# A change to a kernel

A Trainium2 kernel in raw Bass. Each change is traced through the code before it is run; then its result is given, and at the end why.

## The inputs

From the reference program:

~~~python
D_MODEL = 1024
BATCH = 1
SEQ = 512
DEPTH = 1
CTX_LEN = 256
GRID_W = 64
CHUNK = 64
EPS = 1e-6
GLA_HEADS = 4
GLA_DK = 64
GLA_DV = 128
GLA_INNER = GLA_HEADS * GLA_DV
GLA_RANK = 16
GLA_GATE_NORM = 16.0
SSD_HEADS = 8
SSD_P = 64
SSD_N = 64
SSD_GROUPS = 2
SSD_INNER = SSD_HEADS * SSD_P
SSD_CONV_DIM = SSD_INNER + 2 * SSD_GROUPS * SSD_N
CONV_K = 3
D_MIX = GLA_INNER + SSD_INNER
D_FF = -(-8 * D_MODEL // (3 * 256)) * 256
PROJ_SIZES = (GLA_HEADS * GLA_DK, GLA_HEADS * GLA_DK, GLA_INNER, GLA_INNER, 2 * GLA_RANK,
              SSD_INNER, SSD_CONV_DIM, 2 * SSD_HEADS)
D_IN_PROJ = sum(PROJ_SIZES)
PROJ_SPLITS = tuple(int(s) for s in np.cumsum(PROJ_SIZES)[:-1])
DEPTH_2 = 2
N_BRANCH = 4
BRANCH_WIDTH = 256
HEAD_DIM = 64
N_HEADS = BRANCH_WIDTH // HEAD_DIM
MLA_Q_RANK = 256
MLA_KV_RANK = 128
MLA_NOPE_DIM = 64
MLA_ROPE_DIM = 32
MLA_V_DIM = BRANCH_WIDTH // N_HEADS
ROPE_BASE = 10000.0
CONV_CH = BRANCH_WIDTH
CONV_WIDTH = 31
FORGET_BIAS_INIT = 3.0
TOP_K = 2
def setup_inputs(seed=0):
    out = dict(first_inputs(seed))
    for name, value in second_inputs(seed + 1).items():
        if name != "x":
            out[name + "_2"] = value
    return out
def setup_inputs(seed=0):
    import zlib
    import numpy as np
    out = dict(_drawn_inputs(seed))
    spreads = {}
    factors = {'conv_b': 4.02,
     'gla_bg_f': 2.769,
     'gla_bg_b': 2.969,
     'b_gate_2': 8.0,
     'b_forget_2': 56.232,
     'mla_q_norm_2': 8.0,
     'mla_kv_norm_2': 8.0,
     'conv_b_2': 6.546,
     'conv_ln_g_2': 7.291,
     'conv_ln_b_2': 8.0,
     'b_router_group_2': 4.623,
     'b_router_expert_2': 6.121}
    for name, (base, spread) in spreads.items():
        noise = np.random.default_rng([zlib.crc32(name.encode()), seed]).standard_normal(out[name].shape)
        drawn = base * np.exp(spread * noise) if base else spread * noise
        out[name] = jnp.asarray(drawn.astype(out[name].dtype))
    for name, factor in factors.items():
        out[name] = (out[name] * factor).astype(out[name].dtype)
    return out
~~~

## The kernel

This version passes the check below. Parts that the changes do not touch are left out, as marked.

~~~python
from contextlib import ExitStack, contextmanager
import concourse.bass as bass
from concourse import mybir
F32 = mybir.dt.float32
I32 = mybir.dt.int32
U32 = mybir.dt.uint32
ALU = mybir.AluOpType
ACT = mybir.ActivationFunctionType
AX = mybir.AxisListType
P = 128
D = 1024
KD = D // P
LAT, CTX = 512, 256
LT, CT = LAT // P, CTX // P
NT = LT + CT
HB = 512
# ... lines 17 to 23 left out
FT = FF // P
ROWS, GW = LAT // 64, 64
CONV_T = 6
C_Q, C_V, C_R, C_LR, C_Z, C_X, C_DT = 0, 512, 1024, 1536, 1568, 2080, 2848
LAYERS = 2
EPS_B = 1e-5
ALPHA = (2.0 * LAYERS) ** 0.25
H2 = 4
MD = 96
RD = 16
ARENA = 25000
# ... lines 35 to 46 stand in the diff
            return ctx.enter_context(nc.sbuf_tensor(name, shape, dt))
# ... lines 48 to 54 stand in the diff
                spare = [s for n, s in block_sems.items() if n not in taken] if table is layer_sems else []
                if spare:
                    n = next(n for n in block_sems if n not in taken)
                    taken.add(n)
                    table[name] = block_sems[n]
                else:
                    table[name] = ctx.enter_context(nc.semaphore(name if table is not layer_sems else "layer_" + name))
            return table[name]
        taken = set()
        @contextmanager
        def in_layer(engine):
# ... lines 66 to 69 left out
        ps = ctx.enter_context(nc.psum_tensor("banks", [P, 8, HB], F32))
        x_res = sb("x_res", [P, LT, D])
        hT = sb("hT", [P, KD, LAT + CTX])
        ring = sb("ring", [P, SLOTS, KD, HB])
        arena = sb("arena", [P, ARENA])
        ident = sb("ident", [P, P])
        u_le = sb("u_le", [P, P])
        u_ge = sb("u_ge", [P, P])
        u_lt = sb("u_lt", [P, P])
        n_ge = sb("n_ge", [P, P])
        ones = sb("ones", [P, P])
        nones = sb("nones", [P, P])
        causal = sb("causal", [P, P])
        eps_a = sb("eps_a", [P, 1])
        eps_b = sb("eps_b", [P, 1])
        one_c = sb("one_c", [P, 1])
        half_pi = sb("half_pi", [P, 1])
        cols = sb("cols", [P, 96 + 22 + 54])
# ... lines 88 to 103 left out
        def rendezvous(eng, name):
            passed[name] = passed.get(name, 0) + 1
            eng.drain().then_inc(S("stage_done"), 1)
            eng.wait_ge(S("stage_done"), 4 * passed[name])
        def mm(out, pairs):
            pairs = list(pairs)
            for i, (l, r) in enumerate(pairs):
                last = nc.tensor.matmul(out, l, r, start=(i == 0), stop=(i == len(pairs) - 1))
            return last
# ... lines 113 to 120 left out
        def slot(n):
            return ring[:, n % SLOTS, :, :]
        def load(sp, n, it, halves):
            sp.wait_ge(S("chunk_free"), n + 1 + SLOTS * it)
            for dst, src in halves:
                sp.dma_start(dst, src).then_inc(S(f"chunk_in{n % SLOTS}"), 16)
        def landed(pe, n, it):
            pe.wait_ge(S(f"chunk_in{n % SLOTS}"), 32 * (n // SLOTS + 1) + 32 * it)
# ... lines 129 to 133 left out
        def A(at, *shape):
            return cut(at, *shape)[0]
# ... lines 136 to 220 left out
        def mod_act(act):
            act.dma_start(mod_tmp[0:8, :], t["c"][0].rearrange("(k p) -> k p", p=P)).then_inc(S("cond_in"), 16)
            act.dma_start(mod_tmp[8:16, :], t["c_ctx"].rearrange("(k p) -> k p", p=P)).then_inc(S("cond_in"), 16)
            act.dma_start(mod_bias[0:2, :], t["b_mod"].broadcast_to([2, 6 * D])).then_inc(S("small_in"), 16)
# ... lines 225 to 233 left out
            nc.scalar.activation(c_silu, ps[:, 5, 0:16].rearrange("p (r k) -> p k r", r=2), ACT.Silu).then_inc(S("cond_silu"), 1)
            act.wait_ge(S("mod_free"), SLOTS + 12)
            act.dma_start(mod_tmp[0:96, :], mod_row[0:2, :].rearrange("r (k p) -> r k p", p=P)).then_inc(S("mod_turned"), 16)
        def mod_pe(pe):
            pe.sem_inc(S("chunk_free"), SLOTS)
            pe.wait_ge(S("cond_in"), 32)
            nc.tensor.transpose(ps[:, 5, 0:16], mod_tmp[0:16, :], ident[0:16, 0:16]).then_inc(S("cond_acc"), 1)
            pe.wait_ge(S("cond_silu"), 1)
            pe.sem_inc(S("mod_acc"), 1)
            for it, u in rounds(pe, 12, SLOTS):
                landed(pe, N_MOD + u, it)
                pe.wait_ge(S("mod_free"), it * SLOTS + u + 1)
                mm(ps[0:2, u, :], [(c_silu[:, k, :], slot(N_MOD + u)[:, k, :]) for k in range(KD)]).then_inc(S("mod_acc"), 1)
                pe.drain().then_inc(S("chunk_free"), 1)
# ... lines 248 to 251 left out
            nc.tensor.transpose(ps[:, 4, 96:192], mod_tmp[0:96, :], ident[0:96, 0:96]).then_inc(S("cols_acc"), 1)
# ... lines 253 to 257 left out
        def mod_dve(dve):
            V = nc.vector
            dve.wait_ge(S("small_in"), 7 * 16)
            dve.sem_inc(S("mod_free"), SLOTS)
            for it, u in rounds(dve, 12, SLOTS):
                dve.wait_ge(S("mod_acc"), it * SLOTS + u + 2)
                at = bass.ds(it * (SLOTS * HB) + u * HB, HB)
                V.tensor_tensor(mod_row[0:2, at], ps[0:2, u, :], mod_bias[0:2, at], ALU.add).then_inc(S("mod_free"), 1)
# ... lines 266 to 274 left out
            for r, chunk, g in ((0, 1, 0), (1, 1, 0), (0, 4, 8)):
                at = 48 * r + 8 * chunk
# ... lines 277 to 280 left out
        def rms_act(act, name, rows, junk):
# ... lines 282 to 285 left out
            nc.scalar.activation(stat[:, 8:8 + n], stat[:, 0:n], ACT.Sqrt, bias=eps_a[:, :], scale=1.0 / D).then_inc(S(name + "_rms"), 1)
        def rms_dve(dve, name, rows, dst):
# ... lines 288 to 292 left out
            for i, row in enumerate(rows):
                V.tensor_scalar(dst[:, i, :], row, stat[:, 16 + i:17 + i], None, ALU.mult).then_inc(S(name + "_hat"), 1)
        def turn_pe(pe, name, src, tiles, need, bank0=0, nk=KD):
# ... lines 296 to 337 left out
        def proj_pe(pe):
# ... lines 339 to 343 left out
            for c, i, c0, w in row_jobs:
                if c != chunk:
                    if chunk >= 0:
                        pe.drain().then_inc(S("chunk_free"), 1)
                    landed(pe, N_IN + c, 0)
                    chunk = c
                mm(ps[:, bank(), 0:w], [(hT[:, k, tok_of(i)], slot(N_IN + c)[:, k, c0:c0 + w]) for k in range(KD)]).then_inc(S("proj_acc"), 1)
                g += 1
            for c, k0, w in col_jobs:
                if c != chunk:
                    pe.drain().then_inc(S("chunk_free"), 1)
# ... lines 355 to 431 left out
        def proj_dve(dve):
# ... lines 433 to 458 left out
            for k in range(CONV_T):
                lat = xbc[:, k, 0:LAT].rearrange("p (a b) -> p a b", b=GW)
                ctxl = xbc[:, k, LAT:LAT + CTX]
                for n, (dy, dx) in enumerate(pairs):
                    wcol = convw_c[:, 6 * (3 * dy + dx) + k:6 * (3 * dy + dx) + k + 1]
                    src = img[:, k, dy:dy + ROWS, dx:dx + GW]
# ... lines 465 to 469 left out
                for dx in range(3):
                    wcol = convw_c[:, 6 * (3 + dx) + k:6 * (3 + dx) + k + 1]
                    src = line[:, k, dx:dx + CTX]
# ... lines 473 to 596 left out
        def ssd_pe(pe):
            m = 0
            for n, (d, i) in enumerate(SCAN):
# ... lines 600 to 606 left out
                mm(ps[:, 2, 8:16], [(ones[:, :], a)]).then_inc(S("ssd_cum"), 1)
                pe.wait_ge(S("ssd_xw"), n + 1)
                mm(ps[:, 5, :], [(xb_tok[:, i, 512:640], s_xw)]).then_inc(S("ssd_bx"), 1)
# ... lines 610 to 735 left out
        def out_pe(pe):
            turn_pe(pe, "o_turn", o_mix, LT, "merged")
            pe.wait_ge(S("o_turn_free"), KD)
            for j in range(2):
# ... lines 740 to 746 left out
                pe.drain().then_inc(S("chunk_free"), 1)
# ... lines 748 to 766 left out
        def up_sp(sp):
            for it, u in rounds(sp, UP, SLOTS):
                n = N_GU + u if not isinstance(it, int) else N_GU + it * SLOTS + u
                r = it if not isinstance(it, int) else 0
                at = bass.ds(it * (SLOTS * 256) + u * 256, 256)
                load(sp, n, r, [(slot(n)[:, :, 256 * h:256 * (h + 1)], t[w][0][:, at].rearrange("(k p) n -> p k n", p=P))
                                for h, w in enumerate(("w_gate", "w_up"))])
        def up_pe(pe):
            pe.wait_ge(S("ffn_turn_free"), KD)
            for it, u in rounds(pe, UP, SLOTS):
# ... lines 777 to 779 left out
                for f in range(2):
                    b = 4 * (u % 2) + 2 * f
                    pe.wait_ge(S("ffn_free"), it * (2 * SLOTS) + 2 * u + f + 1)
                    mm(ps[:, b, :], [(slot(n)[:, k, P * f:P * (f + 1)], hT[:, k, 0:LAT]) for k in range(KD)])
                    mm(ps[:, b + 1, :], [(slot(n)[:, k, 256 + P * f:256 + P * (f + 1)], hT[:, k, 0:LAT]) for k in range(KD)]).then_inc(S("ffn_acc"), 1)
                pe.drain().then_inc(S("chunk_free"), 1)
        def up_act(act):
            for it, u in rounds(act, UP, SLOTS):
                for f in range(2):
# ... lines 789 to 791 left out
                    nc.scalar.activation(ffn_sil[:, f, :], ps[:, 4 * (u % 2) + 2 * f, :], ACT.Silu).then_inc(S("ffn_silu"), 1)
        def up_dve(dve):
            dve.sem_inc(S("ffn_free"), 4)
            for it, u in rounds(dve, UP, SLOTS):
                for f in range(2):
                    g = it * (2 * SLOTS) + 2 * u + f
                    dve.wait_ge(S("ffn_silu"), g + 1)
                    dst = hid[:, bass.ds(g, 1), :].rearrange("p a b -> p (a b)") if not isinstance(it, int) else hid[:, g, :]
                    nc.vector.tensor_tensor(dst, ffn_sil[:, f, :], ps[:, 4 * (u % 2) + 2 * f + 1, :], ALU.mult).then_inc(S("ffn_free"), 1)
        def down_rows(n):
            return ring[:, n % SLOTS, 0:4, :].rearrange("p (f h) n -> p f (h n)", f=2)
# ... lines 803 to 806 left out
        def down_pe(pe):
            for j in range(UP):
# ... lines 809 to 815 left out
                pe.drain().then_inc(S("chunk_free"), 1)
# ... lines 817 to 856 left out
        w_br = A(6144, 4, 2, D)
        merged = A(14336, KD, LAT)
        gate_s = A(18432, 2, LAT)
        gate_t = A(19456, 2, LAT)
        w_rt = A(6144, KD, 36)
# ... lines 862 to 865 left out
        gix = A(6676, LT * 8).bitcast(U32).rearrange("p (a b) -> p a b", a=LT)
        emx = A(6708, LT, 8)
        eix = A(6740, LT * 8).bitcast(U32).rearrange("p (a b) -> p a b", a=LT)
# ... lines 869 to 876 left out
        oh = A(6988, 2, LT, NE)
        ohs = A(7244, LT, NE)
        rank = A(7372, LT, NE)
        cnt = A(7500, NE)
        over_n = A(7532, NE)
        over_end = A(7564, NE)
        over_at = A(7596, NE)
        rt_t = A(7628, 2 * LT, NE)
        r_ = A(7884, 2 * LT)
        o_ = A(7892, 2 * LT)
        q_ = A(7900, 2 * LT)
        b_ = A(7908, 2 * LT)
# ... lines 889 to 909 stand in the diff
        ang = A(272, 3, LT, RD)
        f_bias = sb("f_bias", [P, H2])
        f_log = sb("f_log", [P, LT, H2])
        f_tmp = sb("f_tmp", [P, LT, H2])
# ... lines 914 to 922 stand in the diff
        def rope_pool(pool):
            g = nc.gpsimd
# ... lines 925 to 934 stand in the diff
            nc.scalar.activation(ang[:, 1, :, :], ang[:, 0, :, :], ACT.Abs)
            act.drain()
            nc.scalar.activation(rope[:, 0, :, :], ang[:, 1, :, :], ACT.Sin, scale=-1.0, bias=half_pi[:, :])
        def rope_pe(pe):
            pe.wait_ge(S("pos_float"), 1)
            nc.tensor.transpose(ps[:, 0, 0:LT], pos_f[:, :], ident[0:LT, 0:LT]).then_inc(S("pos_acc"), 1)
        def rope_dve(dve):
            V = nc.vector
            dve.wait_ge(S("pos_in"), 16)
            V.tensor_copy(pos_f[:, :], pos_i[:, :]).then_inc(S("pos_float"), 1)
            dve.wait_ge(S("pos_acc"), 1)
# ... lines 946 to 961 left out
        def at_layer(name, lay):
            return t[name][bass.ds(lay, 1)]
        def layer_consts_act(act, lay):
            rows = [(0, "mla_q_norm_2", 2), (2, "mla_kv_norm_2", 1), (3, "b_gate_2", 32), (97, "conv_b_2", 2),
# ... lines 966 to 981 left out
        def mla_pe(pe, R):
            pe.wait_ge(S("rows_in"), 7 * 16)
            nc.tensor.transpose(ps[:, 7, 0:103], rows_tmp[0:103, :], ident[0:103, 0:103]).then_inc(S("c2_acc"), 1)
            pe.sem_inc(S("x_ready"), LT)
            turn_pe(pe, "x_turn", x_res, LT, "x_ready")
            pe.wait_ge(S("x_turn_free"), KD)
            landed(pe, N_Z0, R)
            for i in range(LT):
                mm(ps[:, 2 + i, 0:420], [(hT[:, k, tok_of(i)], slot(N_Z0)[:, k, 0:420]) for k in range(KD)]).then_inc(S("z0_acc"), 1)
            pe.drain().then_inc(S("chunk_free"), 1)
# ... lines 992 to 994 left out
            for i in range(LT):
                mm(ps[:, 2 + i, 0:384], [(cq_t[:, k, tok_of(i)], slot(N_UQ)[:, k, 0:384]) for k in range(2)]).then_inc(S("uq_acc"), 1)
            for i in range(LT):
                pe.wait_ge(S("uq_free"), i + 1)
                mm(ps[:, 2 + i, :], [(ckv_t[:, tok_of(i)], slot(N_UQ)[:, 2, :])]).then_inc(S("uq_acc"), 1)
            pe.drain().then_inc(S("chunk_free"), 1)
            pe.wait_ge(S("roped"), 1)
            for g in range(2 * H2):
                src = (q_raw, k_raw)[g % 2]
# ... lines 1004 to 1009 left out
        def mla_act(act):
# ... lines 1011 to 1029 left out
            def scaled(k, t0, w, src):
                dst = cq_t[:, k, :] if k < 2 else ckv_t
# ... lines 1032 to 1034 left out
            for i in range(LT):
                act.wait_ge(S("uq_acc"), i + 1)
                A_(q_raw[:, i, :, :], ps[:, 2 + i, 0:384].rearrange("p (h d) -> p h d", h=H2), ACT.Copy).then_inc(S("uq_free"), 1)
# ... lines 1038 to 1044 left out
            for g in range(2 * H2):
                act.wait_ge(S("mqk_acc"), g + 1)
                A_((mq_t, mk_t)[g % 2][0:MD, g // 2, :], ps[0:MD, 6 + g % 2, :], ACT.Copy).then_inc(S("mqk_free"), 1)
# ... lines 1048 to 1102 left out
        def soft_pe(pe, nm, q, k, v, p, pt, row=None):
            def scores(u):
# ... lines 1105 to 1112 left out
                nc.tensor.matmul(ps[:, u % 2, w - P:w], ident[:, :], causal[:, :], start=False, stop=True).then_inc(S(nm + "_acc"), 1)
# ... lines 1114 to 1133 left out
        def soft_act(act, nm, p, pt, scale, branch):
            def turned(u):
# ... lines 1136 to 1139 left out
                nc.scalar.activation(pt[h % 2][:, 0:i + 1, tok_of(i)], ps[:, 2 + u % 2, 0:(i + 1) * P].rearrange("p (a b) -> p a b", b=P),
                                     ACT.Copy).then_inc(S(nm + "_ptc"), 1)
# ... lines 1142 to 1168 left out
        def pj_pe(pe, R):
# ... lines 1170 to 1174 left out
            for n, tiles in ((N_SB, (0, 1, 2, 3)), (N_VV, None), (N_CV, (2, 3, 0, 1)), (N_FX, (0, 1, 2, 3))):
                landed(pe, n, R)
                for j in tiles or range(LT):
# ... lines 1178 to 1182 left out
                    mm(ps[:, bank(), :], pairs).then_inc(S("pj_acc"), 1)
                    g += 1
                pe.drain().then_inc(S("chunk_free"), 1)
# ... lines 1186 to 1250 left out
        def conv_pe(pe):
            pe.wait_ge(S("cv_full"), 1)
            mm(ps[:, 0, :], [(ones[:, :], c_acc[:, k, :]) for k in range(2)]).then_inc(S("cv_mean"), 1)
            pe.wait_ge(S("cv_sq"), 1)
            mm(ps[:, 1, :], [(ones[:, :], c_sq[:, k, :]) for k in range(2)]).then_inc(S("cv_var"), 1)
# ... lines 1256 to 1360 left out
        def gate_pe(pe, R):
            pe.wait_ge(S("wbr_in"), 4 * 16)
            for j in range(8):
                br, half = divmod(j, 2)
                landed(pe, N_GT + j, R)
                for d in range(4):
# ... lines 1367 to 1371 left out
                    mm(ps[:, 4 + g % 4, :], [(w_br[:, br, k, c0:c0 + P], yT[:, br, k, :]) for k in range(2)]).then_inc(S("gt_acc"), 1)
                pe.drain().then_inc(S("chunk_free"), 1)
            pe.wait_ge(S("gt_free"), 32)
            for j in range(2):
                landed(pe, N_WO + j, R)
                for i in range(LT):
                    mm(ps[:, 2 * i + j, :], [(merged[:, k, tok_of(i)], slot(N_WO + j)[:, k, :]) for k in range(KD)]).then_inc(S("wo_acc"), 1)
                pe.drain().then_inc(S("chunk_free"), 1)
# ... lines 1380 to 1390 left out
        def gate_dve(dve):
            V = nc.vector
            for g in range(32):
                j, d = divmod(g, 4)
                dst = merged[:, 4 * (j % 2) + d, :]
# ... lines 1396 to 1409 left out
        def ln_load(act, lay, which):
            act.dma_start(ln_row[:, 0, :], at_layer(which + "_g_2", lay).broadcast_to([P, D])).then_inc(S(which + "_in"), 16)
            act.dma_start(ln_row[:, 1, :], at_layer(which + "_b_2", lay).broadcast_to([P, D])).then_inc(S(which + "_in"), 16)
# ... lines 1413 to 1434 left out
        def route_act(act, lay):
# ... lines 1436 to 1440 left out
            act.dma_start(x_rows.rearrange("(t p) d -> p t d", p=P), x_res[:, :, :]).then_inc(S("rows_out"), 16)
# ... lines 1442 to 1447 left out
        def route_pe(pe):
            pe.sem_inc(S("m_ready"), LT)
            turn_pe(pe, "m_turn", x_res, LT, "m_ready")
            pe.wait_ge(S("m_turn_free"), KD)
# ... lines 1452 to 1458 left out
            mm(ps[:, 3, 128:160], [(ones[:, :], ohs[:, j, :]) for j in range(LT)]).then_inc(S("rank_acc"), 1)
        def route_dve(dve):
            V = nc.vector
            dr = dve.drain
# ... lines 1463 to 1480 left out
            dr()
            V.tensor_tensor(gohm, iota[:, None, 0:4].to_broadcast([P, LT, 4]), gidx[:, :, None].to_broadcast([P, LT, 4]), ALU.is_equal)
            dr()
            V.tensor_tensor(gsel, lg[:, :, 4:36].rearrange("p t (g e) -> p t g e", g=GROUPS),
                            gohm[:, :, :, None].to_broadcast([P, LT, GROUPS, PER_GROUP]), ALU.mult)
            dr()
            V.tensor_reduce(ing, gsel.rearrange("p t g e -> p t e g"), AX.X, ALU.add)
            dr()
            for i in range(LT):
                V.max(emx[:, i, :], ing[:, i, :])
            dr()
# ... lines 1492 to 1498 left out
            dr()
            V.reciprocal(e_w[:, 0, :], e_w[:, 0, :])
            for j in range(2):
                V.scalar_tensor_tensor(eid[:, j, :], gidx, float(PER_GROUP), eid[:, j, :], ALU.mult, ALU.add)
            dr()
            V.tensor_tensor(e_w[:, 0, :], e_w[:, 0, :], grp_p, ALU.mult)
            for j in range(2):
                V.tensor_tensor(oh[:, j, :, :], iota[:, None, :].to_broadcast([P, LT, NE]), eid[:, j, :][:, :, None].to_broadcast([P, LT, NE]), ALU.is_equal)
            dr()
            V.tensor_tensor(e_w[:, 1, :], e_w[:, 1, :], e_w[:, 0, :], ALU.mult)
            V.tensor_tensor(ohs, oh[:, 0, :, :], oh[:, 1, :, :], ALU.add)
            dr().then_inc(S("chosen"), 1)
            dve.wait_ge(S("rank_acc"), 1)
# ... lines 1512 to 1521 stand in the diff
            V.tensor_tensor(over_at, over_end, over_n, ALU.subtract)
            V.tensor_tensor(ove_t, over_end[:, None, :].to_broadcast([P, OVER, NE]), iota[:, 0:OVER][:, :, None].to_broadcast([P, OVER, NE]), ALU.is_le)
            dr()
            V.tensor_reduce(ove_f, ove_t, AX.X, ALU.add)
# ... lines 1526 to 1532 stand in the diff
            dr()
            V.tensor_reduce(r_, rt_t, AX.X, ALU.add)
            dr()
# ... lines 1536 to 1552 stand in the diff
            V.tensor_tensor(o_, o_, b_, ALU.mult)
            dr()
# ... lines 1555 to 1568 stand in the diff
            for j in range(2 * LT):
                g.indirect_dma_start(out=slot_tok, out_offset=bass.IndirectOffsetOnAxis(ap=tab_i[:, j:j + 1], axis=0),
# ... lines 1571 to 1598 stand in the diff
                    up_loads(b, it + R, lay * NE + it * 2 + b)
# ... lines 1600 to 1728 stand in the diff
            def body(b, c, n, it):
# ... lines 1730 to 1756 stand in the diff
                                         in_offset=bass.IndirectOffsetOnAxis(ap=row_i[:, j * LT + i:j * LT + i + 1].bitcast(U32), axis=0)).then_inc(S("comb_in"), 16)
        def combine_dve(dve, lay):
            V = nc.vector
            dve.wait_ge(S("comb_in"), 2 * LT * 16 * lay + 2 * LT * 16)
            V.tensor_scalar(x_res[:, :, :], x_res[:, :, :], ALPHA, None, ALU.mult)
            dve.drain()
            for j in range(2):
                for i in range(LT):
                    V.scalar_tensor_tensor(x_res[:, i, :], comb[:, i, j, :], e_w[:, j, i:i + 1], x_res[:, i, :], ALU.mult, ALU.add)
                dve.drain()
        def set_back(eng, name, n, clear=()):
            eng.drain().then_inc(S("all_done"), 1)
            eng.wait_ge(S("all_done"), n * 4 + 4)
            if name == "pool":
                eng.sem_inc(S("clearing"), 1)
                for s in clear:
                    eng.sem_clear(s)
                eng.drain().then_inc(S("set_back"), 1)
            eng.wait_ge(S("set_back"), n + 1)
        @block.sync
        def _(sp):
# ... lines 1778 to 1782 left out
            with in_layer("sp"), sp.Fori(0, LAYERS, 1) as lay:
# ... lines 1784 to 1989 left out
~~~

## The check

Each version is built for the chip and then run in the instruction-level simulator with its race detector on. The run must end, and the outputs must be finite and agree with the reference within bounds. A version can fail by a data race, a semaphore race, a deadlock, NaN or inf, wrong values, a read of memory that it has not written, or a refusal by the build. The simulator fills memory that was never written with NaN and refuses most reads of bytes that still belong to an earlier tile.

## Change 1, to the kernel above

~~~diff
--- before.py
+++ after.py
@@ -35,12 +35,13 @@
 CW = 31
 NE, EF = 32, 256
 GROUPS, PER_GROUP = 4, 8
-XBLK = 40
-OVER = XBLK - NE
+CAP = 80
+OVER = (2 * LAT - 1) // CAP
+XBLK = NE + OVER
 NEG = -1.0e30
 SLOTS = 4
 A_CHUNKS = 12 + 6 + 2 + 11 + 11
-B_CHUNKS = 5 + 1 + 8 + 2 + 2 * XBLK
+B_CHUNKS = 5 + 1 + 8 + 2 + 2 * NE
 def build(nc, t):
     with ExitStack() as ctx:
         def sb(name, shape, dt=F32):
@@ -48,7 +49,7 @@
         ring_sems, block_sems, layer_sems = {}, {}, {}
         inside = {"now": False}
         RING = {"chunk_free", "all_done", "set_back", "clearing", "out_done",
-                "tab_zero", "tab_put", "tab_in", "xg_in0", "xg_in1", "comb_in"} | {f"chunk_in{n}" for n in range(SLOTS)}
+                "tab_zero", "tab_put", "tab_in", "ov_in", "y_fill", "xg_in0", "xg_in1", "comb_in"} | {f"chunk_in{n}" for n in range(SLOTS)}
         def S(name):
             table = ring_sems if name in RING else layer_sems if inside["now"] else block_sems
             if name not in table:
@@ -889,21 +890,23 @@
         tab_i = A(7916, 2 * LT).bitcast(I32)
         row_i = A(7924, 2 * LT).bitcast(I32)
         ove_f = A(7932, OVER)
-        ove_i = A(7940, OVER).bitcast(I32)
-        ove_t = A(7948, OVER, NE)
-        tok_tab = A(8204, XBLK).bitcast(I32)
-        tok_cur = [A(8244, 1).bitcast(I32), A(8245, 1).bitcast(I32)]
-        xg = A(8246, 2, D)
-        xg_t = A(10294, 2, KD, P)
-        e_sil = A(12342, 2, EF)
-        e_h = A(12854, 2, EF)
-        e_ht = A(13366, 2, 2, P)
-        yb = A(13878, 2, D)
-        comb = A(15926, LT, 2, D)
+        ove_i = A(7944, OVER).bitcast(I32)
+        go_f = A(7956, 2)
+        go_i = A(7958, 2).bitcast(I32)
+        ove_t = A(7960, OVER, NE)
+        tok_tab = A(8344, XBLK).bitcast(I32)[0:CAP, :]
+        tok_cur = [A(8388, 1).bitcast(I32)[0:CAP, :], A(8389, 1).bitcast(I32)[0:CAP, :]]
+        xg = A(8392, 2, D)[0:CAP]
+        xg_t = A(10440, 2, KD, CAP)
+        e_sil = A(11720, 2, 2, CAP)
+        e_ht = A(12040, 2, 2, CAP)
+        yb = A(12360, 2, D)[0:CAP]
+        comb = A(14408, LT, 2, D)
         rope = sb("rope", [P, 2, LT, RD])
         iota = sb("iota", [P, NE])
         tok_id = sb("tok_id", [P, LT], I32)
-        zero_i = sb("zero_i", [P, XBLK], I32)
+        zero_i = sb("zero_i", [CAP, XBLK], I32)
+        seen_over = sb("seen_over", [P, 1])
         pos_i = A(0, P)[0:LT, :].bitcast(I32)
         pos_f = A(128, P)[0:LT, :]
         freq = A(256, RD)
@@ -914,9 +917,9 @@
         bn = A(24200, LT, 2, 6)
         mv = A(24300, LT, 2)
         c2 = cols[:, 0:103]
-        slot_tok = nc.dram_tensor("slot_token", [P * XBLK, 1], I32, kind="Internal").ap()
+        slot_tok = nc.dram_tensor("slot_token", [CAP * XBLK, 1], I32, kind="Internal").ap()
         x_rows = nc.dram_tensor("x_rows", [LAT, D], F32, kind="Internal").ap()
-        y_rows = nc.dram_tensor("y_rows", [XBLK * P, D], F32, kind="Internal").ap()
+        y_rows = nc.dram_tensor("y_rows", [XBLK * CAP, D], F32, kind="Internal").ap()
         N_B = A_CHUNKS
         LAYER_ROUNDS = B_CHUNKS // SLOTS
         N_Z0, N_UQ, N_SB, N_VV, N_CV, N_FX, N_GT, N_WO, N_EX = (N_B + j for j in (0, 1, 2, 3, 4, 5, 6, 14, 16))
@@ -925,10 +928,14 @@
             g.iota(iota[:, :], pattern=[[1, NE]], base=0, channel_multiplier=0, allow_small_or_imprecise_dtypes=True)
             g.iota(tok_id[:, :], pattern=[[P, LT]], base=0, channel_multiplier=1)
             g.memset(zero_i[:, :], 0)
+            g.memset(seen_over[:, :], 0.0)
             for j in range(RD):
                 last = g.memset(freq[:, j:j + 1], float(10000.0 ** (-j / RD)))
             pool.drain().then_inc(S("freq_full"), 1)
         def rope_act(act):
+            for at in range(0, OVER * CAP, LAT):
+                n = min(LAT, OVER * CAP - at)
+                act.dma_start(y_rows[NE * CAP + at:NE * CAP + at + n, :], t["x"][0][0:n, :]).then_inc(S("y_fill"), 16)
             act.dma_start(pos_i[:, :], t["positions_2"][0].rearrange("(t p) -> t p", p=P)).then_inc(S("pos_in"), 16)
             act.wait_ge(S("ang_red"), 1)
             nc.scalar.activation(rope[:, 1, :, :], ang[:, 0, :, :], ACT.Sin)
@@ -1512,10 +1519,10 @@
             V.tensor_copy(rank, ps[:, 3, 0:128].rearrange("p (t n) -> p t n", t=LT))
             V.tensor_copy(cnt, ps[:, 3, 128:160])
             dr()
-            V.tensor_scalar(over_n, cnt, 128.5, None, ALU.is_gt)
-            dr()
-            for m in (256.5, 384.5):
-                V.scalar_tensor_tensor(over_n, cnt, m, over_n, ALU.is_gt, ALU.add)
+            V.tensor_scalar(over_n, cnt, CAP + 0.5, None, ALU.is_gt)
+            dr()
+            for m in range(2, (LAT - 1) // CAP + 1):
+                V.scalar_tensor_tensor(over_n, cnt, m * CAP + 0.5, over_n, ALU.is_gt, ALU.add)
                 dr()
             V.tensor_tensor_scan(over_end, ones[:, 0:NE], over_n, 0.0, ALU.mult, ALU.add)
             dr()
@@ -1526,7 +1533,13 @@
             dr()
             V.tensor_scalar(ove_f, ove_f, float(NE - 1), None, ALU.min)
             dr()
-            V.tensor_copy(ove_i, ove_f).then_inc(S("over_ready"), 1)
+            V.tensor_copy(ove_i, ove_f)
+            V.tensor_copy(go_f[:, 0:1], over_end[:, NE - 1:NE])
+            V.tensor_copy(go_f[:, 1:2], seen_over[:, :])
+            dr()
+            V.tensor_copy(go_i, go_f)
+            V.scalar_tensor_tensor(seen_over[:, :], go_f[:, 0:1], 0.5, seen_over[:, :], ALU.is_gt, ALU.add)
+            dr().then_inc(S("over_ready"), 1)
             ohf = oh.rearrange("p j t e -> p j (t e)")
             tf = rt_t.rearrange("p (j t) e -> p j (t e)", j=2)
             V.tensor_tensor(tf, ohf, rank.rearrange("p t e -> p (t e)")[:, None, :].to_broadcast([P, 2, LT * NE]), ALU.mult)
@@ -1536,17 +1549,17 @@
             V.tensor_tensor(rt_t, oh.rearrange("p j t e -> p (j t) e"), over_at[:, None, :].to_broadcast([P, 2 * LT, NE]), ALU.mult)
             dr()
             V.tensor_reduce(o_, rt_t, AX.X, ALU.add)
-            V.tensor_scalar(q_, r_, 127.5, None, ALU.is_gt)
+            V.tensor_scalar(q_, r_, CAP - 0.5, None, ALU.is_gt)
             dr()
             ef = eid.rearrange("p j t -> p (j t)")
             V.tensor_scalar(o_, o_, float(NE - 1), None, ALU.add)
             V.tensor_copy(b_, q_)
             dr()
-            for m in (255.5, 383.5):
-                V.scalar_tensor_tensor(q_, r_, m, q_, ALU.is_gt, ALU.add)
+            for m in range(2, (LAT - 1) // CAP + 1):
+                V.scalar_tensor_tensor(q_, r_, m * CAP - 0.5, q_, ALU.is_gt, ALU.add)
                 dr()
             V.tensor_tensor(o_, o_, q_, ALU.add)
-            V.scalar_tensor_tensor(r_, q_, -float(P), r_, ALU.mult, ALU.add)
+            V.scalar_tensor_tensor(r_, q_, -float(CAP), r_, ALU.mult, ALU.add)
             dr()
             V.tensor_tensor(o_, o_, ef, ALU.subtract)
             dr()
@@ -1555,14 +1568,14 @@
             V.tensor_tensor(b_, o_, ef, ALU.add)
             dr()
             V.scalar_tensor_tensor(q_, r_, float(XBLK), b_, ALU.mult, ALU.add)
-            V.scalar_tensor_tensor(o_, b_, float(P), r_, ALU.mult, ALU.add)
+            V.scalar_tensor_tensor(o_, b_, float(CAP), r_, ALU.mult, ALU.add)
             dr()
             V.tensor_copy(tab_i, q_)
             V.tensor_copy(row_i, o_)
             dr().then_inc(S("placed"), 1)
         def route_pool(pool, lay):
             g = nc.gpsimd
-            g.dma_start(slot_tok.rearrange("(p b) a -> p (b a)", p=P), zero_i[:, :]).then_inc(S("tab_zero"), 16)
+            g.dma_start(slot_tok.rearrange("(p b) a -> p (b a)", p=CAP), zero_i[:, :]).then_inc(S("tab_zero"), 16)
             pool.wait_ge(S("tab_zero"), 16 * lay + 16)
             pool.sem_inc(S("clearing"), 1)
             pool.wait_ge(S("placed"), 1)
@@ -1571,28 +1584,29 @@
                                      in_=tok_id[:, j % LT:j % LT + 1], in_offset=None).then_inc(S("tab_put"), 16)
             pool.wait_ge(S("tab_put"), 2 * LT * 16 * lay + 2 * LT * 16)
             pool.sem_inc(S("clearing"), 1)
-            g.dma_start(tok_tab, slot_tok.rearrange("(p b) a -> p (b a)", p=P)).then_inc(S("tab_in"), 16)
+            g.dma_start(tok_tab, slot_tok.rearrange("(p b) a -> p (b a)", p=CAP)).then_inc(S("tab_in"), 16)
             pool.wait_ge(S("tab_in"), 16 * lay + 16)
             pool.sem_inc(S("clearing"), 1)
             pool.wait_ge(S("rows_out"), 16)
         def ex_up(b):
             return N_EX + max(2 * b - 1, 0)
         def ex_down(b):
-            return N_EX + min(2 * b + 2, 2 * XBLK - 1)
-        def gu_load(sp, n, r, wg, wu):
-            load(sp, n, r, [(slot(n)[:, :, 0:EF], wg.rearrange("a (k p) n -> p (a k) n", p=P)),
-                            (slot(n)[:, :, EF:2 * EF], wu.rearrange("a (k p) n -> p (a k) n", p=P))])
-        def dn_load(sp, n, r, wd):
+            return N_EX + min(2 * b + 2, 2 * NE - 1)
+        def gu_halves(n, wg, wu):
+            return [(slot(n)[:, :, 0:EF], wg.rearrange("a (k p) n -> p (a k) n", p=P)),
+                    (slot(n)[:, :, EF:2 * EF], wu.rearrange("a (k p) n -> p (a k) n", p=P))]
+        def dn_halves(n, wd):
             v = wd.rearrange("a (f p) n -> p (a f) n", p=P)
-            load(sp, n, r, [(down_rows(n)[:, f, :], v[:, f, :]) for f in range(2)])
+            return [(down_rows(n)[:, f, :], v[:, f, :]) for f in range(2)]
+        def overflows(eng):
+            eng.wait_ge(S("over_ready"), 1)
+            return eng.If(eng.value_load(go_i[0:1, 0:1], min_val=0, max_val=OVER) > 0)
         def experts_sp(sp, lay, R):
             w = [t[k].rearrange("l e k n -> (l e) k n") for k in ("w_exp_gate_2", "w_exp_up_2", "w_exp_down_2")]
             def up_loads(n, r, e):
-                gu_load(sp, ex_up(n), r, w[0][bass.ds(e, 1)], w[1][bass.ds(e, 1)])
+                load(sp, ex_up(n), r, gu_halves(ex_up(n), w[0][bass.ds(e, 1)], w[1][bass.ds(e, 1)]))
             def down_loads(n, r, e):
-                dn_load(sp, ex_down(n), r, w[2][bass.ds(e, 1)])
-            def over(n):
-                return lay * NE + sp.value_load(ove_i[0:1, bass.ds(n, 1)], min_val=0, max_val=NE - 1)
+                load(sp, ex_down(n), r, dn_halves(ex_down(n), w[2][bass.ds(e, 1)]))
             up_loads(0, R, lay * NE)
             with sp.Fori(0, NE // 2 - 1, 1) as it:
                 for b in (1, 2):
@@ -1600,129 +1614,138 @@
                     down_loads(b - 1, it + R, lay * NE + it * 2 + (b - 1))
             up_loads(NE - 1, R, lay * NE + (NE - 1))
             down_loads(NE - 2, R, lay * NE + (NE - 2))
-            sp.wait_ge(S("over_ready"), 1)
-            up_loads(NE, R, over(0))
             down_loads(NE - 1, R, lay * NE + (NE - 1))
-            with sp.Fori(0, OVER // 2 - 1, 1) as it:
-                for b in (1, 2):
-                    up_loads(NE + b, it + R, over(it * 2 + b))
-                    down_loads(NE + b - 1, it + R, over(it * 2 + (b - 1)))
-            up_loads(XBLK - 1, R, over(OVER - 1))
-            down_loads(XBLK - 2, R, over(OVER - 2))
-            down_loads(XBLK - 1, R, over(OVER - 1))
+            with overflows(sp):
+                sp.wait_ge(S("chunk_free"), N_B + B_CHUNKS + SLOTS + SLOTS * R)
+                sp.sem_inc(S("ov_dn"), 1)
+                with sp.Fori(0, OVER, 1) as k:
+                    e = lay * NE + sp.value_load(ove_i[0:1, bass.ds(k, 1)], min_val=0, max_val=NE - 1)
+                    sp.wait_ge(S("ov_dn"), k + 1)
+                    for dst, src in gu_halves(0, w[0][bass.ds(e, 1)], w[1][bass.ds(e, 1)]) + dn_halves(1, w[2][bass.ds(e, 1)]):
+                        sp.dma_start(dst, src).then_inc(S("ov_w"), 16)
+                sp.wait_ge(S("ov_dn"), OVER + 1)
         def steps(eng, body, first, last):
             first()
-            with eng.Fori(0, (XBLK - 2) // 2, 1) as it:
+            with eng.Fori(0, NE // 2 - 1, 1) as it:
                 for u in range(2):
                     body(it * 2 + (u + 1), (u + 1) % 2, u + 1, it)
             last()
         def experts_pe(pe, lay, R):
-            ps_x = ps[:, 0:2, :].rearrange("p a (b n) -> p (a b) n", n=P)
-            def turn_x(b, c, n, it):
-                pe.wait_ge(S(f"xg_in{c}"), 16 * (n // 2 + 1) + 16 * it + 8 * XBLK * lay)
-                if not (isinstance(b, int) and b == 0):
-                    pe.wait_ge(S("ex_xt"), b)
+            def turn_rows(c):
                 for k in range(KD):
-                    last = nc.tensor.transpose(ps_x[:, k, :], xg[:, c, k * P:(k + 1) * P], ident[:, :])
-                last.then_inc(S("ex_tx"), 1)
+                    last = nc.tensor.transpose(ps[:, k // 4, (k % 4) * CAP:(k % 4 + 1) * CAP], xg[:, c, k * P:(k + 1) * P], ident[0:CAP, 0:CAP])
+                return last
+            def gate_up(c, w):
+                for m in range(4):
+                    last = mm(ps[:, 2 + c, m * CAP:(m + 1) * CAP], [(w[:, k, m * P:(m + 1) * P], xg_t[:, c, k, :]) for k in range(KD)])
+                return last
+            def rows_out(c, w):
+                for h in range(2):
+                    last = mm(ps[0:CAP, 4 + 2 * c + h, :], [(e_ht[:, c, f, :], w[:, f, h * HB:(h + 1) * HB]) for f in range(2)])
+                return last
+            def turn_x(c, n, it):
+                pe.wait_ge(S(f"xg_in{c}"), 16 * (n // 2 + 1) + 16 * it + 8 * NE * lay)
+                turn_rows(c).then_inc(S("ex_tx"), 1)
             def up(b, c, n, it):
                 j, r = ex_up(n), R + it
                 landed(pe, j, r)
                 pe.wait_ge(S("ex_xt"), b + 1)
-                if n >= 2 or not isinstance(it, int):
-                    pe.wait_ge(S("ex_hid"), b - 1 + 1)
-                mm(ps[:, 2 + c, :], [(xg_t[:, c, k, :], slot(j)[:, k, :]) for k in range(KD)]).then_inc(S("ex_gu"), 1)
+                gate_up(c, slot(j)).then_inc(S("ex_gu"), 1)
                 pe.drain().then_inc(S("chunk_free"), 1)
-            def turn_h(b, c):
-                pe.wait_ge(S("ex_hid"), b + 1 + 1)
-                if not (isinstance(b, int) and b == 0):
-                    pe.wait_ge(S("ex_ht"), b)
-                for f in range(2):
-                    last = nc.tensor.transpose(ps[:, 4, f * P:(f + 1) * P], e_h[:, c, f * P:(f + 1) * P], ident[:, :])
-                last.then_inc(S("ex_th"), 1)
             def down(b, c, n, it):
                 j, r = ex_down(n), R + it
                 landed(pe, j, r)
-                pe.wait_ge(S("ex_ht"), b + 1)
-                pe.wait_ge(S("ex_yb"), b + 1)
-                for h in range(2):
-                    last = mm(ps[:, 6 + h, :], [(e_ht[:, c, f, :], down_rows(j)[:, f, h * HB:(h + 1) * HB]) for f in range(2)])
-                last.then_inc(S("ex_dn"), 1)
+                pe.wait_ge(S("ex_hid"), b + 1)
+                if n >= 2 or not isinstance(it, int):
+                    pe.wait_ge(S("ex_yb"), b + 1)
+                rows_out(c, down_rows(j)).then_inc(S("ex_dn"), 1)
                 pe.drain().then_inc(S("chunk_free"), 1)
             def first():
-                turn_x(0, 0, 0, 0)
+                turn_x(0, 0, 0)
                 up(0, 0, 0, 0)
-                turn_x(1, 1, 1, 0)
-                turn_h(0, 0)
+                turn_x(1, 1, 0)
             def body(b, c, n, it):
                 up(b, c, n, it)
+                turn_x(1 - c, n + 1, it)
                 down(b - 1, 1 - c, n - 1, it)
-                turn_x(b + 1, 1 - c, n + 1, it)
-                turn_h(b, c)
             def last():
-                b = XBLK - 1
+                b = NE - 1
                 up(b, 1, b, 0)
                 down(b - 1, 0, b - 1, 0)
-                turn_h(b, 1)
                 down(b, 1, b, 0)
             steps(pe, body, first, last)
+            with overflows(pe):
+                pe.wait_ge(S("ex_yb"), NE + 2)
+                with pe.Fori(0, OVER, 1) as k:
+                    pe.wait_ge(S("ov_x"), k + 1)
+                    turn_rows(0).then_inc(S("ov_tx"), 1)
+                    pe.wait_ge(S("ov_xt"), k + 2)
+                    pe.wait_ge(S("ov_w"), 4 * 16 * k + 4 * 16)
+                    gate_up(0, slot(0)).then_inc(S("ov_gu"), 1)
+                    pe.wait_ge(S("ov_hid"), k + 1)
+                    pe.wait_ge(S("ov_yb"), k + 1)
+                    rows_out(0, down_rows(1)).then_inc(S("ov_dn"), 1)
         def experts_act(act):
             A_ = nc.scalar.activation
-            xt = xg_t.rearrange("p c k n -> p c (k n)")
+            def copy_turned(c):
+                return A_(xg_t[:, c, :, :].rearrange("p (a k) n -> p a (k n)", a=2), ps[:, 0:2, 0:4 * CAP], ACT.Copy)
+            def silu_gate(c):
+                return A_(e_sil[:, c, :, :].rearrange("p a n -> p (a n)"), ps[:, 2 + c, 0:2 * CAP], ACT.Silu)
+            def put(rows, c):
+                return act.dma_start(y_rows[rows, :], yb[:, c, :])
             def copy_x(b, c, first=False):
                 act.wait_ge(S("ex_tx"), b + 1)
                 if not first:
                     act.wait_ge(S("ex_gu"), b - 1)
-                for a in range(2):
-                    last = A_(xt[:, c, a * HB:(a + 1) * HB], ps[:, a, :], ACT.Copy)
-                last.then_inc(S("ex_xt"), 1)
-            def silu(b, c):
+                copy_turned(c).then_inc(S("ex_xt"), 1)
+            def silu(b, c, first=False):
                 act.wait_ge(S("ex_gu"), b + 1)
-                act.wait_ge(S("ex_hid"), b)
-                A_(e_sil[:, c, :], ps[:, 2 + c, 0:EF], ACT.Silu).then_inc(S("ex_sil"), 1)
-            def copy_h(b, c, first=False):
-                act.wait_ge(S("ex_th"), b + 1)
                 if not first:
-                    act.wait_ge(S("ex_dn"), b - 1)
-                A_(e_ht[:, c, :, :], ps[:, 4, 0:2 * P].rearrange("p (a b) -> p a b", a=2), ACT.Copy).then_inc(S("ex_ht"), 1)
+                    act.wait_ge(S("ex_hid"), b)
+                silu_gate(c).then_inc(S("ex_sil"), 1)
             def store(b, c):
-                act.wait_ge(S("ex_yb"), b + 1 + 1)
-                act.dma_start(y_rows[bass.ds(b * P, P), :], yb[:, c, :]).then_inc(S(f"yb_out{c}"), 16)
+                act.wait_ge(S("ex_yb"), b + 2 + 1)
+                put(bass.ds(b * CAP, CAP), c).then_inc(S(f"yb_out{c}"), 16)
             def first():
                 copy_x(0, 0, True)
-                act.wait_ge(S("ex_gu"), 1)
-                A_(e_sil[:, 0, :], ps[:, 2, 0:EF], ACT.Silu).then_inc(S("ex_sil"), 1)
+                silu(0, 0, True)
                 copy_x(1, 1, True)
-                copy_h(0, 0, True)
             def body(b, c, n, it):
                 silu(b, c)
                 copy_x(b + 1, 1 - c)
-                act.wait_ge(S("ex_th"), b + 1)
-                act.wait_ge(S("ex_dn"), b)
-                A_(e_ht[:, c, :, :], ps[:, 4, 0:2 * P].rearrange("p (a b) -> p a b", a=2), ACT.Copy).then_inc(S("ex_ht"), 1)
                 store(b - 1, 1 - c)
             def last():
-                b = XBLK - 1
+                b = NE - 1
                 silu(b, 1)
-                copy_h(b, 1)
                 store(b - 1, 0)
                 store(b, 1)
             steps(act, body, first, last)
+            with overflows(act):
+                act.sem_inc(S("ov_xt"), 1)
+                with act.Fori(0, OVER, 1) as k:
+                    act.wait_ge(S("ov_tx"), k + 1)
+                    copy_turned(0).then_inc(S("ov_xt"), 1)
+                    act.wait_ge(S("ov_gu"), k + 1)
+                    silu_gate(0).then_inc(S("ov_sil"), 1)
+                    act.wait_ge(S("ov_yb"), k + 2)
+                    put(bass.ds(k * CAP + NE * CAP, CAP), 0).then_inc(S("ov_out"), 16)
         def experts_dve(dve):
             V = nc.vector
+            def hidden(c):
+                return V.tensor_tensor(e_ht[:, c, :, :].rearrange("p a n -> p (a n)"), e_sil[:, c, :, :].rearrange("p a n -> p (a n)"),
+                                       ps[:, 2 + c, 2 * CAP:4 * CAP], ALU.mult)
+            def copy_rows(c):
+                return V.tensor_copy(yb[:, c, :], ps[0:CAP, 4 + 2 * c:6 + 2 * c, :].rearrange("p a n -> p (a n)"))
             def mult(b, c):
                 dve.wait_ge(S("ex_sil"), b + 1)
-                if not isinstance(b, int) or b >= 2:
-                    dve.wait_ge(S("ex_th"), b)
-                V.tensor_tensor(e_h[:, c, :], e_sil[:, c, :], ps[:, 2 + c, EF:2 * EF], ALU.mult).then_inc(S("ex_hid"), 1)
+                hidden(c).then_inc(S("ex_hid"), 1)
             def rows(b, c, n, it):
                 dve.wait_ge(S("ex_dn"), b + 1)
                 if n >= 2 or not isinstance(it, int):
                     dve.wait_ge(S(f"yb_out{c}"), 16 * ((n + 2) // 2) + 16 * it)
-                V.tensor_copy(yb[:, c, :], ps[:, 6:8, :].rearrange("p a n -> p (a n)")).then_inc(S("ex_yb"), 1)
+                copy_rows(c).then_inc(S("ex_yb"), 1)
             def first():
-                dve.sem_inc(S("ex_hid"), 1)
-                dve.sem_inc(S("ex_yb"), 1)
+                dve.sem_inc(S("ex_yb"), 2)
                 for c in range(2):
                     dve.sem_inc(S(f"yb_out{c}"), 16)
                 mult(0, 0)
@@ -1730,27 +1753,50 @@
                 mult(b, c)
                 rows(b - 1, 1 - c, n - 1, it)
             def last():
-                b = XBLK - 1
+                b = NE - 1
                 mult(b, 1)
                 rows(b - 1, 0, b - 1, 0)
                 rows(b, 1, b, 0)
             steps(dve, body, first, last)
+            with overflows(dve):
+                dve.sem_inc(S("ov_yb"), 1)
+                dve.sem_inc(S("ov_out"), 16)
+                dve.wait_ge(S("yb_out0"), 16 * (NE // 2 + 1))
+                with dve.Fori(0, OVER, 1) as k:
+                    dve.wait_ge(S("ov_sil"), k + 1)
+                    hidden(0).then_inc(S("ov_hid"), 1)
+                    dve.wait_ge(S("ov_dn"), k + 2)
+                    dve.wait_ge(S("ov_out"), 16 * k + 16)
+                    copy_rows(0).then_inc(S("ov_yb"), 1)
         def experts_pool(pool):
             g = nc.gpsimd
+            def rows(b, c):
+                g.tensor_copy(tok_cur[c], tok_tab[:, bass.ds(b, 1)] if not isinstance(b, int) else tok_tab[:, b:b + 1])
+                pool.drain()
+                return g.indirect_dma_start(out=xg[:, c, :], out_offset=None, in_=x_rows,
+                                            in_offset=bass.IndirectOffsetOnAxis(ap=tok_cur[c].bitcast(U32), axis=0))
             def gather(b, c, first=False):
                 if not first:
                     pool.wait_ge(S("ex_tx"), b - 1)
-                g.tensor_copy(tok_cur[c], tok_tab[:, bass.ds(b, 1)] if not isinstance(b, int) else tok_tab[:, b:b + 1])
-                pool.drain()
-                g.indirect_dma_start(out=xg[:, c, :], out_offset=None, in_=x_rows,
-                                     in_offset=bass.IndirectOffsetOnAxis(ap=tok_cur[c].bitcast(U32), axis=0)).then_inc(S(f"xg_in{c}"), 16)
+                rows(b, c).then_inc(S(f"xg_in{c}"), 16)
             gather(0, 0, True)
             gather(1, 1, True)
-            with pool.Fori(0, XBLK // 2 - 1, 1) as it:
+            with pool.Fori(0, NE // 2 - 1, 1) as it:
                 for c in range(2):
                     gather(it * 2 + (c + 2), c)
+            with overflows(pool):
+                before = pool.value_load(go_i[0:1, 1:2], min_val=0, max_val=LAYERS - 1) * (16 * OVER)
+                pool.wait_ge(S("ex_tx"), NE)
+                with pool.Fori(0, OVER, 1) as k:
+                    pool.wait_ge(S("ov_xt"), k + 1)
+                    pool.sem_inc(S("clearing"), 1)
+                    rows(k + NE, 0).then_inc(S("ov_in"), 16)
+                    pool.wait_ge(S("ov_in"), before + 16 * k + 16)
+                    pool.sem_inc(S("ov_x"), 1)
+                pool.wait_ge(S("ov_out"), 16 * OVER + 16)
+            pool.wait_ge(S("y_fill"), 16 * -(-OVER * CAP // LAT))
             for c in range(2):
-                pool.wait_ge(S(f"yb_out{c}"), 16 * (XBLK // 2 + 1))
+                pool.wait_ge(S(f"yb_out{c}"), 16 * (NE // 2 + 1))
             for i in range(LT):
                 for j in range(2):
                     g.indirect_dma_start(out=comb[:, i, j, :], out_offset=None, in_=y_rows,
~~~

### Trace

1. The diff, in order:
 - Constants: CAP=80, OVER=1023//80=12, XBLK=44. B_CHUNKS=16+64=80, so LAYER_ROUNDS=20.
 - RING gains ov_in and y_fill.
 - Arena offsets from ove_i to comb; zero_i becomes [80,44]; seen_over is new; slot_tok is [3520,1] and y_rows [3520,1024].
 - rope_pool zeroes seen_over; rope_act fills y_rows 2560..3519.
 - route_dve: thresholds on CAP, plus go_f, go_i and seen_over. route_pool: views with p=80.
 - Expert loops on all engines: 32 static blocks, no hidden transpose, banks 4..7 split by c. A conditional overflow loop uses the ov_* semaphores.

2. Arena. ove_f 7932..7944, ove_i ..7956, go_f ..7958, go_i ..7960, ove_t +384 = 8344, tok_tab +44 = 8388, tok_cur 8388 and 8389. Then xg 8392+2048=10440, xg_t +1280=11720, e_sil +320=12040, e_ht +320=12360, yb +2048=14408, comb +8192=22600. Nothing overlaps, and the end is below the old 24118.

3. Placement. For m in 1..6, `cnt > m*80+0.5` counts blocks beyond the first. A count of 81 gives 1; 512 gives 6. The sum over experts is at most 12 = OVER. For r=79, q=0 and the block is e. For r=80, q=1, r becomes 0 and the block is 31+over_at+1. The table index r*44+b is at most 79*44+43=3519, and the row index b*80+r at most 3519. Both are in bounds. Each rewrite of q_ has `dr()` after it, and `V.tensor_copy(b_, q_)` is drained before the loop.

4. go_i: does any read come before its write? go_f gets over_end and the old seen_over, then `dr()`, then go_i is copied and seen_over updated, then `dr().then_inc(S("over_ready"), 1)`. Each engine waits over_ready>=1 before value_load. The pool memset of seen_over precedes its drain and freq_full. Closed.

5. Chunks. Block 0 up is N_EX, block 1 up +1, block 0 down +2; block 31 up is +61, block 30 down +62, block 31 down min(64,63)=+63. SP loads in that order and PE consumes in it. Each trip moves 4 chunks, matching SLOTS*it. SP's overflow wait, N_B+80+4+4R, is the count after every chunk is drained.

6. PE, transposes. turn_rows writes 4*80=320 columns in each of banks 0 and 1, and copy_turned reads exactly those. turn_x(b+1) follows up(b), which waited ex_xt>=b+1, so copy_x(b) has read the banks. For it=0,u=0, xg_in0 must reach 32: gathers 0 and 2. For it=14,u=1, xg_in1 must reach 256, the 16th gather, block 31. Per layer 16*16=256=8*NE. Agrees.

7. up lost its ex_hid wait. Can PE write bank 2+c while DVE reads the block b-2 up columns? Prior trip ends with down(b-2), which waits `ex_hid` >= b-1, so hidden(b-2) is finished. For b=2, down(0) waited ex_hid>=1. For b=31, down(29) waited 30. That wait covers it.

8. mult lost its ex_th wait. Can hidden(b) overwrite e_ht[c] while down(b-2) reads it? The preceding rows(b-2) waited ex_dn>=b-1, incremented by the last matmul of down(b-2). Closed on DVE's own order. silu(b) waits ex_hid>=b, so e_sil[c] is free. copy_x waits ex_gu>=b-1, so xg_t[c] is free.

9. Output banks. ex_yb starts at 2. down(b) waits b+1, so rows(b-2) is copied from banks 4+2c and 5+2c. store(b) waits b+3, so rows(b) is done. rows(2it) waits yb_out0>=16(it+1), rows(30) waits 256, and the pool's final count is 272 = 16+16 stores. No collision between engines in one bank: `rows(b)` waits `ex_dn`, `down(b)` waits `ex_yb`, and c alternates between neighbouring blocks.

10. Matmul shapes. gate_up: stationary [128,128], moving [128,80], four closed groups in one bank. The Trainium skill's PSUM page says `first_mm` clears bits and not data, so a finished group keeps its sums. Columns 0:160 are gate and 160:320 up, matching the weight halves. rows_out contracts 128 hidden units twice into ps[0:80], 512 columns, one bank. Transposes take ident[0:80,0:80]. Legal.

11. Progress for b=1: ACT copy_x(1) in first; PE up(1), turn_x(2), down(0) on hid>=1; ACT silu(1), copy_x(2), store(0); DVE mult(1), rows(0). ACT's copy_x(2) comes before store(0), so PE's next up is fed. No cycle. Last trip b=30, then block 31, likewise.

12. Overflow loop, if entered. ov_w reaches 64(k+1) for four DMAs. SP's load k waits ov_dn>=k+1, its own 1 plus k from PE; DVE waits k+2. ov_xt k+1 gates the gather and k+2 gates gate_up; ov_x lets PE turn. ov_yb starts at 1: PE waits k+1, ACT k+2. ov_out starts at 16, DVE waits 16k+16, pool finishes at 208. ov_in persists across layers, offset by `before` = 192 per earlier overflowing layer. Counts agree at k=0, 6 and 11.

13. y_fill. Two DMAs of 512 and 448 rows total 960=12*80. Pool waits 32 before combining, so even unused overflow rows hold finite data. Is ACT's overflow `put` into the same rows ordered after the fill? ACT issues both and never waits y_fill; the only wait is pool's, after the loop. The Trainium skill's DMA page says two DMAs on one queue are not ordered, so this is a possible write-write race. It needs an expert with more than 80 tokens in layer 0. The mean is 1024/32=32; the router bias values that could skew it are not printed. The fill is also issued a whole layer earlier.

14. Clearing. ov_* outside RING are layer semaphores; the clear list is in left-out lines. All engines leave their branches before set_back, and pool waits ov_out first. Semaphore total cannot be formed; spares are reused.

15. Weighing. The static path has every removed wait covered by a neighbouring one. The weak point is the unwaited y_fill against an overflow put, met only if some expert passes 80 tokens, two and a half times the mean. The riskiest access on the usual path is hidden(b) into e_ht, closed by rows(b-2)'s ex_dn wait. The forecast is a pass, with a data race as the main alternative.

Verdict before the run: it passes the check (chance of passing: 73 in 100).

### Result

The version failed with a semaphore race.

~~~text
SemaphoreRace: Pool (I-7858) clears semaphore 105:layer_over_ready from 1 to 0 and is not ordered after SP (I-548)'s wait for it >= 1, which this update can make false again: on hardware the wait may pass before that, after it, or never.
~~~

## Trying a fix

The message sets Pool's clear of `layer_over_ready`, from 1 to 0, against SP's wait for at least 1. That wait stands in `overflows(sp)`. Before the change SP waited and then loaded overflow chunks which PE had to consume, so PE's arrival at `set_back` also covered SP. Now SP waits after `down_loads(NE - 1, ...)`; with `go_i` at 0 nothing follows that another engine waits for. `set_back` counts four arrivals per layer, likely without SP. In the taken branch SP's last `ov_dn` wait, for `OVER + 1`, has the same gap. The repair needs an SP signal after the whole `If`, awaited by Pool before clearing. Raising `over_ready` to 2 serves both paths, covers SP's reads of `go_i` and `ove_i`, and takes no new semaphore.

~~~diff
--- before.py
+++ after.py
@@ -1625,4 +1625,5 @@
                         sp.dma_start(dst, src).then_inc(S("ov_w"), 16)
                 sp.wait_ge(S("ov_dn"), OVER + 1)
+            sp.sem_inc(S("over_ready"), 1)
         def steps(eng, body, first, last):
             first()
@@ -1796,4 +1797,5 @@
                 pool.wait_ge(S("ov_out"), 16 * OVER + 16)
             pool.wait_ge(S("y_fill"), 16 * -(-OVER * CAP // LAT))
+            pool.wait_ge(S("over_ready"), 2)
             for c in range(2):
                 pool.wait_ge(S(f"yb_out{c}"), 16 * (NE // 2 + 1))
~~~

DVE's increment and SP's give exactly 2, and Pool clears only after both. SP increments after its own wait for DVE's increment, so the other engines' waits for 1 stay sound. SP's increment needs nothing that Pool does later, so no cycle arises. The remaining risks are the unwaited `y_fill` against an overflow store in layer 0, and faults in a later layer that this stop hid. The clear was reached without a data race, which favours a pass. Chance of passing: 84 in 100.

The patched version passed the check.

The run confirms that no race remains which the check reports; the patched version was not run on a chip. The patch cures the fault: Pool waits for SP's increment, placed after the whole `If`. In exchange Pool's gathers into `comb` also wait for SP to leave its branch. Pool could instead wait just before its clears in `set_back`. Whether SP joins `set_back` rests on left-out lines. The two hunks were not tested apart.

## Why change 1 failed

A clear must be ordered after every wait that it could make false again; the message applies this to SP's wait. Before the change SP's wait for `over_ready` was followed by loads that raised `chunk_in`, which PE's `landed` needed before PE could reach `all_done`. That protected the wait indirectly.

On a chip nothing forces SP past the wait before the clear. A late SP would find 0 there and stop: the next layer's increment of `over_ready` comes after PE's `landed` waits, which need loads that SP has yet to issue. Between SP's last static load and the clear those weights must still land and be used, so harm is possible but not shown (not run).

The trace in hindsight. Step 14 went wrong: "All engines leave their branches before set_back". It likely assumed that SP takes part, although `eng.wait_ge(S("all_done"), n * 4 + 4)` counts four and the layer has five engines. Step 4 closed `over_ready` on its increment alone and never asked what orders SP's wait before the clear.

The diff showed it. The removed code had `sp.wait_ge(S("over_ready"), 1)` followed by `up_loads(NE, R, over(0))`, a load PE consumed; the new wait is followed only by a conditional block. Step 12 recounted `ov_dn` but skipped SP's closing `sp.wait_ge(S("ov_dn"), OVER + 1)`: 1 + 12 = 13 is reached, yet SP tells nobody.

Step 13's unwaited `y_fill` against an overflow `put` is untouched in the patched version. Its pass suggests that layer 0 did not reach that case or that it was not flagged; it does not settle the chip.

To carry over. When a wait moves to the end of an engine's work and its semaphore is cleared each layer, check that this engine signals something afterwards that the clearing engine's chain awaits, on the taken and the untaken branch alike. Count the barrier's participants against the engines.
